# A change to a kernel

A Trainium2 kernel in Tile for eight cores. Each change is traced through the code before it is run; then its result is given, and at the end why.

## The inputs

From the reference program:

~~~python
D_MODEL = 1024
BATCH = 1
SEQ = 256
DEPTH = 2
BLOCK = 128
EPS = 1e-6
ROPE_BASE = 10000.0
MLA_HEADS = 8
MLA_NOPE = 64
MLA_ROPE = 32
MLA_V = 64
MLA_Q_RANK = 384
MLA_KV_RANK = 256
RET_HEADS = 8
RET_DK = 64
RET_DV = 128
SWA_HEADS = 16
SWA_KV_HEADS = 2
SWA_DIM = 64
WINDOW = 128
SB_HEADS = 8
SB_DIM = 64
D_FF = 3584
N_EXPERTS = 8
TOP_K = 2
MOE_BLOCK = 256
AB_SPLITS = (MLA_Q_RANK, MLA_KV_RANK, MLA_ROPE, RET_HEADS * RET_DK, RET_HEADS * RET_DK, RET_HEADS * RET_DV, RET_HEADS * RET_DV)
AB_IN = sum(AB_SPLITS)
AB_MIX = MLA_HEADS * MLA_V + RET_HEADS * RET_DV
CD_SPLITS = (SWA_HEADS * SWA_DIM, SWA_KV_HEADS * SWA_DIM, SWA_KV_HEADS * SWA_DIM, SB_HEADS * SB_DIM, SB_HEADS * SB_DIM, SB_HEADS * SB_DIM)
CD_IN = sum(CD_SPLITS)
CD_MIX = SWA_HEADS * SWA_DIM + SB_HEADS * SB_DIM
kernel_name = "hybrid_mla_retention_swa_stickbreak_moe"
_drawn_inputs = setup_float32
def setup_float32(seed: int = 0) -> dict:
    key = jax.random.key(0)
    ks = iter(jax.random.split(key, 32))
    NE = (DEPTH + 1) // 2
    NO = DEPTH // 2
    def w(shape, fan_in):
        return jax.random.normal(next(ks), shape, jnp.float32) * (fan_in ** -0.5)
    def gain(shape):
        return 1.0 + 0.02 * jax.random.normal(next(ks), shape, jnp.float32)
    return {
        'x': jax.random.normal(next(ks), (BATCH, SEQ, D_MODEL), jnp.float32),
        'ab_norm': gain((NE, D_MODEL)),
        'ab_w_in': w((NE, D_MODEL, AB_IN), D_MODEL),
        'mla_q_norm': gain((NE, MLA_Q_RANK)),
        'mla_w_uq': w((NE, MLA_Q_RANK, MLA_HEADS * (MLA_NOPE + MLA_ROPE)), MLA_Q_RANK),
        'mla_kv_norm': gain((NE, MLA_KV_RANK)),
        'mla_w_ukv': w((NE, MLA_KV_RANK, MLA_HEADS * (MLA_NOPE + MLA_V)), MLA_KV_RANK),
        'ret_gn': gain((NE, RET_HEADS * RET_DV)),
        'ab_w_out': w((NE, AB_MIX, D_MODEL), AB_MIX),
        'ffn_norm': gain((NE, D_MODEL)),
        'ffn_w_gate': w((NE, D_MODEL, D_FF), D_MODEL),
        'ffn_w_up': w((NE, D_MODEL, D_FF), D_MODEL),
        'ffn_w_down': w((NE, D_FF, D_MODEL), D_FF),
        'cd_norm': gain((NO, D_MODEL)),
        'cd_w_in': w((NO, D_MODEL, CD_IN), D_MODEL),
        'swa_sinks': 0.5 * jax.random.normal(next(ks), (NO, SWA_HEADS), jnp.float32),
        'cd_w_out': w((NO, CD_MIX, D_MODEL), CD_MIX),
        'moe_norm': gain((NO, D_MODEL)),
        'moe_router': w((NO, D_MODEL, N_EXPERTS), D_MODEL),
        'moe_w_gate': w((NO, N_EXPERTS, D_MODEL, D_FF), D_MODEL),
        'moe_w_up': w((NO, N_EXPERTS, D_MODEL, D_FF), D_MODEL),
        'moe_w_down': w((NO, N_EXPERTS, D_FF, D_MODEL), D_FF),
        'final_norm': gain((D_MODEL,)),
    }
def setup_float32(seed=0):
    import zlib
    import numpy as np
    out = dict(_drawn_inputs(seed))
    spreads = {}
    factors = {'mla_q_norm': 8.0,
     'mla_kv_norm': 3.275,
     'ret_gn': 3.955,
     'cd_norm': 3.147,
     'swa_sinks': 26.665,
     'final_norm': 7.989,
     'ffn_norm': 3.0,
     'moe_norm': 4.513}
    for name, (base, spread) in spreads.items():
        noise = np.random.default_rng([zlib.crc32(name.encode()), seed]).standard_normal(out[name].shape)
        drawn = base * np.exp(spread * noise) if base else spread * noise
        out[name] = __import__('jax').numpy.asarray(drawn.astype(out[name].dtype))
    for name, factor in factors.items():
        out[name] = (out[name] * factor).astype(out[name].dtype)
    return out
def setup_inputs():
    return {k: jnp.asarray(v).astype(jnp.bfloat16) for k, v in setup_float32(0).items()}
~~~

## The kernel

This version passes the check below. Parts that the changes do not touch are left out, as marked.

~~~python
import numpy as np
from concourse import mybir
import concourse.bass as bass
BF = mybir.dt.bfloat16
F16 = mybir.dt.float16
F32 = mybir.dt.float32
I32 = mybir.dt.int32
ALU = mybir.AluOpType
ACT = mybir.ActivationFunctionType
AX = mybir.AxisListType
ALL8 = ("core_a", "core_b", "hbm")
EPS = 1e-6
G8 = [list(range(8))]
NOSYNC = mybir.DependencyInfo(mybir.DependencyClass.NoSync, mybir.DependencyReason.DATA)
SYNC = mybir.DependencyInfo(mybir.DependencyClass.Sync, mybir.DependencyReason.DATA)
def input_shard_spec():
    col = (None, None, ALL8)
    return {
        "mla_w_uq": col,
        "mla_w_ukv": col,
        "ret_gn": (None, ALL8),
        "ffn_norm": (None, ALL8),
# ... lines 23 to 33 left out
def _tables():
    import ml_dtypes
    t = np.arange(256, dtype=np.float32)
    def cs(half):
        inv = (10000.0 ** (-np.arange(half, dtype=np.float32) / half)).astype(np.float32)
        a = t[None, :] * inv[:, None]
        return np.cos(a), np.sin(a)
# ... lines 41 to 48 left out
    iota = np.broadcast_to(np.arange(256.0)[None, :], (128, 256))
# ... lines 50 to 68 left out
    D = np.zeros((8, 128, 512), np.float32)
# ... lines 70 to 81 left out
def kernel(tc, ins, outs, dbg=None):
    nc = tc.nc
    out = outs[0]
    V, S, T, P, Y = nc.vector, nc.scalar, nc.tensor, nc.gpsimd, nc.sync
# ... lines 86 to 91 left out
    def dump(name, ap):
        if dbg is not None:
            dbg(name, ap)
    from contextlib import ExitStack
    es = ExitStack()
    ET = mybir.EngineType
# ... lines 98 to 100 left out
    ap_ = es.enter_context(tc.sbuf_pool(name="acts", bufs=1))
    wk = es.enter_context(tc.sbuf_pool(name="work", bufs=2))
    pp = es.enter_context(tc.psum_pool(name="ps", bufs=8))
    def ps(shape, dt=F32, nm="ps"):
        return pp.tile(shape, dt, name=nm, tag="ps")
    def wt(shape, dt=BF, nm="w"):
        return wp.tile(shape, dt, name=nm, tag="w")
    NLE, SIL = "natural_log_exp_and_others", "silu_and_others"
    def warm(n_):
        w_ = ps([128, 512], nm="warm")
        for _ in range(n_):
            T.matmul(w_[:], zt[:, 0:128], zt[:], start=True, stop=True)
    def table(n_):
        S.preload_act_table_set(n_)
    zt = cp.tile([128, 512], BF, name="zt")
    V.memset(zt[:], 0.0)
    x_sb = ap_.tile([128, 2, 1024], BF, name="x_sb", tag="x")
# ... lines 118 to 120 left out
    B = cp.tile([128, 1024], BF, name="B")
    idb, strictT, dist, causal = B[:, 0:128], B[:, 128:256], B[:, 256:640], B[:, 640:768]
    usel, onesb = B[:, 768:896], B[:, 896:1024]
    S.dma_start(out=B[:, 0:128], in_=tB[:, 0:128])
    Gab = ap_.tile([1, 1024], BF, name="Gab", tag="act")
    S.dma_start(out=Gab[:], in_=ins["ab_norm"][0:1, :])
    Gq = ap_.tile([1, 672], BF, name="Gq", tag="bqk")
    S.dma_start(out=Gq[:, 0:384], in_=ins["mla_q_norm"][0:1, :])
    S.dma_start(out=Gq[:, 384:640], in_=ins["mla_kv_norm"][0:1, :])
    Gown = cp.tile([1, 384], BF, name="Gown")
# ... lines 131 to 137 left out
    C = cp.tile([128, 384], F32, name="C")
    P.memset(B[:, 896:1024], 1.0)
    P.memset(C[:, 256:384], -1.0)
    P.tensor_copy(out=C[:, 0:128], in_=B[:, 0:128])
# ... lines 142 to 144 left out
    wuq = cp.tile([84, 5, 96], BF, name="wuq")
    wukv = cp.tile([84, 4, 128], BF, name="wukv")
# ... lines 147 to 156 left out
    A = cp.tile([128, 1232], F16, name="A")
    Y.dma_start(out=A[:], in_=tA[:, :])
    id16, cosr, sinr, csm, iota = A[:, 0:128], A[:, 128:384], A[:, 384:640], A[:, 640:896], A[:, 896:1152]
    selm, msk = A[0:84, 1152:1216], A[0:84, 1216:1232].rearrange("p (r c) -> p r c", r=8)
    Dt = cp.tile([128, 2, 256], F16, name="Dt")
    PC = cp.tile([128, 20], F32, name="PC")
    gnb = cp.tile([128, 128], BF, name="gnb")
    xo = cp.tile([128, 2, 128], BF, name="xo")
    sink = cp.tile([128, 2], BF, name="sink")
    rtr = cp.tile([128, 8], BF, name="rtr")
    ones_bf = cp.tile([128, 1], BF, name="ones_bf")
    P.memset(ones_bf[:], 1.0)
    epst = cp.tile([128, 1], F32, name="epst")
    P.memset(epst[:], EPS)
    ones32 = cp.tile([128, 1], F32, name="ones32")
# ... lines 172 to 180 left out
    jobs = []
    def job(dst, src_):
        jobs.append((dst, src_))
    job(wvg[:, :, 0:128], win[:, :, bass.ds(pid * 128 + 1696, 128)])
# ... lines 185 to 197 left out
    for w_, n_ in ((wfg, "ffn_w_gate"), (wfu, "ffn_w_up")):
# ... lines 199 to 226 left out
    wd = [ins["moe_w_down"][0, e_].rearrange("(m p) f -> p m f", p=128) for e_ in range(2)]
    def down_tile(nm, m0, cuts, f0, f1):
        a = wt([128, cuts[-1], f1 - f0], nm=nm)
        for a0, a1 in zip(cuts, cuts[1:]):
            e_, r_ = divmod(m0 + a0, 14)
            job(a[:, a0:a1, :], wd[e_][:, r_:r_ + a1 - a0, f0:f1])
        return a
# ... lines 234 to 238 left out
    mark = cp.tile([1, 16], F32, name="mark")
    mark_i = [0]
    def set_gate():
        m_ = P.memset(mark[:, mark_i[0]:mark_i[0] + 1], 0.0)
        mark_i[0] += 1
        tc.add_manual_dep(m_.ins, cc.last_trigger.ins.name, NOSYNC, reason="marks the trigger's issue")
        gate[0] = m_
    def issue(n, to=None):
        for _ in range(to - cur[0] if to is not None else n):
            if cur[0] >= len(jobs):
                return
            d_, s_ = jobs[cur[0]]
            cur[0] += 1
            ld = Y.dma_start(out=d_, in_=s_)
            if gate[0] is not None:
                tc.add_manual_dep(ld.ins, gate[0].ins.name, SYNC, reason="load after exchange")
    bA = ap_.tile([128, 8, 256], F16, name="bA")
    bB = ap_.tile([128, 8, 256], F16, name="bB")
    R1 = ap_.tile([128, 7168], BF, name="R1")
    lat = bA[0:84]
    hA = [bA, bA]
    hT = bA[:].rearrange("p r (a b) -> p r a b", a=2)
    h3T = ap_.tile([128, 8, 32], F16, name="h3T")
    sA = [ap_.tile([128, 8, 2], F32, name=f"sA{i}") for i in range(2)]
    rA = ap_.tile([128, 8, 18], F32, name="rA")
# ... lines 264 to 266 left out
    actm = R1[:].rearrange("p (m f) -> p m f", m=28)
    bufs = [bA, bB, h3T, *sA, rA, R1]
    cc = es.enter_context(tc.collective(replica_groups=G8, shared_outs=[b[:] for b in bufs], sems=22))
    sem_i = [0]
    def gather(dst, src):
        s = cc.sems[sem_i[0]]
        sem_i[0] += 1
        n = cc.remote_dma_broadcast_einops(dst[:], src, remote_sem=s, repeat="R p f -> S p R f")
        cc.wait_inc(s, n, acquire=[dst[:]])
    def a2a(dst, src):
        s = cc.sems[sem_i[0]]
        sem_i[0] += 1
        n = cc.remote_dma_broadcast_einops(dst[:], src, remote_sem=s, rearrange="R p S f -> S p R f")
        cc.wait_inc(s, n, acquire=[dst[:]])
    def pow_rs(dst, src, n, scale=None):
        S.activation(out=dst, in_=src, func=ACT.Ln, scale=1.0 / n if scale is None else scale, bias=epst[0:dst.shape[0], 0:1])
        S.activation(out=dst, in_=dst, func=ACT.Exp, scale=-0.5)
# ... lines 284 to 287 left out
    gab32 = cp.tile([128, 8], F32, name="gab32")
    V.tensor_copy(out=gab32[:], in_=pgab[:])
    ssx = ap_.tile([128, 2], F32, name="ssx")
    junk = ap_.tile([128, 1024], BF, name="junk", tag="junk")
    for j in range(2):
        S.activation(out=junk[:], in_=x_sb[:, j, :], func=ACT.Square, accum_out=ssx[:, j:j + 1])
    r0 = ap_.tile([128, 2], F32, name="r0")
    pow_rs(r0[:], ssx[:], 1024)
    xT = ap_.tile([128, 8, 256], F16, name="xT", tag="t2")
    ptx = [ps([128, 2, 256], BF, "ptx") for _ in range(4)]
    pl = ps([84, 256], nm="pl")
    def lat_mm(k):
        T.matmul(pl[:], wlat[:, k, :], xT[:, k, :], start=k == 0, stop=k == 7)
# ... lines 301 to 314 left out
    lmine = ap_.tile([84, 256], F16, name="lmine")
# ... lines 316 to 320 left out
    P.tensor_scalar(out=uneg, in0=strictT, scalar1=-1.0, scalar2=None, op0=ALU.max)
    P.tensor_scalar(out=usel, in0=uneg, scalar1=1.0, scalar2=None, op0=ALU.add)
    P.tensor_scalar(out=causal, in0=usel, scalar1=-1e30, scalar2=None, op0=ALU.mult)
# ... lines 324 to 329 left out
    wqs = ap_.tile([128, 8, 128], BF, name="wqs", tag="e5")
# ... lines 331 to 338 left out
    gq32 = cp.tile([84, 8], F32, name="gq32")
    V.tensor_copy(out=gq32[:], in_=pgq[:])
    WQ = ap_.tile([84, 5, 128], F16, name="WQ", tag="f1")
    WK = ap_.tile([84, 4, 128], F16, name="WK", tag="f2")
    WV = ap_.tile([84, 4, 64], F16, name="WV")
    P.memset(WK[:, 0:3, 64:128], 0.0)
    V.tensor_tensor(out=WQ[:, :, 0:96], in0=wuq[:], in1=gq32[:, 0:5].unsqueeze(2).broadcast_to([84, 5, 96]), op=ALU.mult)
    S.activation(out=WQ[:, :, 96:112], in_=WQ[:, :, 80:96], func=ACT.Copy)
    S.activation(out=WQ[:, :, 112:128], in_=WQ[:, :, 64:80], func=ACT.Copy)
    V.tensor_tensor(out=WK[:, :, 0:64], in0=wukv[:, :, 0:64], in1=gq32[:, 4:8].unsqueeze(2).broadcast_to([84, 4, 64]), op=ALU.mult)
    V.tensor_tensor(out=WV[:], in0=wukv[:, :, 64:128], in1=gq32[:, 4:8].unsqueeze(2).broadcast_to([84, 4, 64]), op=ALU.mult)
    P.tensor_copy(out=WK[:, 3, 64:128], in_=selm)
    r0q = ap_.tile([128, 2], F32, name="r0q")
    V.tensor_tensor(out=r0q[:], in0=r0[:], in1=r0[:], op=ALU.mult)
    r0n = ap_.tile([128, 2, 2], F32, name="r0n")
    V.tensor_scalar(out=r0n[:, :, 0], in0=r0q[:], scalar1=1.0 / 384, scalar2=None, op0=ALU.mult)
    V.tensor_scalar(out=r0n[:, :, 1], in0=r0q[:], scalar1=1.0 / 256, scalar2=None, op0=ALU.mult)
    r0m = ap_.tile([128, 2], F32, name="r0m")
    V.tensor_scalar(out=r0m[:], in0=r0[:], scalar1=-1.0, scalar2=None, op0=ALU.mult)
# ... lines 358 to 360 left out
    t1 = wk.tile([128, 256], F32, name="t1", tag="t1")
    t2 = wk.tile([128, 256], F32, name="t2", tag="t2")
    V.tensor_tensor(out=t1[:], in0=pqk[:, 0, :], in1=cosr, op=ALU.mult)
    sql = ap_.tile([84, 8, 256], BF, name="sql", tag="t1")
    S.activation(out=sql[:, 0:3, :], in_=lat[:, 0:3, :], func=ACT.Square)
    V.tensor_tensor(out=sql[:, 3:8, :], in0=lat[:, 3:8, :], in1=lat[:, 3:8, :], op=ALU.mult)
# ... lines 367 to 376 left out
    qT = ap_.tile([96, 256], F16, name="qT", tag="f8")
    kT = ap_.tile([96, 256], F16, name="kT", tag="f9")
    sc = float(96 ** -0.5)
    u1 = wk.tile([128, 256], F32, name="u1", tag="t1")
    u2 = wk.tile([128, 256], F32, name="u2", tag="t2")
    V.tensor_tensor(out=u1[64:128, :], in0=pQ[64:128, :], in1=csm[64:128, :], op=ALU.mult)
    msr = ap_.tile([128, 2, 2], F32, name="msr")
    V.tensor_tensor(out=msr[:], in0=pst[:], in1=r0n[:], op=ALU.mult)
    rqk = ap_.tile([128, 2, 2], F32, name="rqk")
    pow_rs(rqk[:], msr[:], 1)
    S.activation(out=qT[0:64, :], in_=pQ[0:64, :], func=ACT.Copy)
    csr = ap_.tile([128, 256], F32, name="csr", tag="e1")
    V.tensor_tensor(out=csr[64:128, :], in0=csm[64:128, :], in1=pb0[64:128, :], op=ALU.mult)
    V.tensor_tensor(out=rqk[:], in0=rqk[:], in1=r0[:].unsqueeze(2).broadcast_to([128, 2, 2]), op=ALU.mult)
    rkh = ap_.tile([128, 2], BF, name="rkh")
    rkl = ap_.tile([128, 2], BF, name="rkl")
    V.tensor_copy(out=rkh[:], in_=rqk[:, :, 1])
    V.tensor_tensor(out=rkl[:], in0=rqk[:, :, 1], in1=rkh[:], op=ALU.subtract)
# ... lines 395 to 398 left out
    V.tensor_tensor(out=u2[64:128, :], in0=pK[64:128, :], in1=csr[64:128, :], op=ALU.mult)
    kbs = ap_.tile([64, 256], F32, name="kbs", tag="e4")
    S.activation(out=kbs[:], in_=pbk[:], func=ACT.Copy)
    V.tensor_tensor(out=qT[64:96, :], in0=u1[64:96, :], in1=u1[96:128, :], op=ALU.add)
    V.tensor_tensor(out=kT[64:96, :], in0=u2[64:96, :], in1=u2[96:128, :], op=ALU.add)
    rqs = ap_.tile([128, 2], F32, name="rqs")
    V.tensor_tensor(out=kT[0:64, :], in0=pK[0:64, :], in1=kbs[:], op=ALU.mult)
    V.tensor_scalar(out=rqs[:], in0=rqk[:, :, 0], scalar1=sc, scalar2=None, op0=ALU.mult)
    V.tensor_tensor(out=t2[:], in0=pqk[:, 1, :], in1=sinr, op=ALU.mult)
    QT = ap_.tile([64, 256], F16, name="QT", tag="f5")
    KT = ap_.tile([64, 256], F16, name="KT", tag="f6")
    P.tensor_tensor(out=QT[:], in0=t1[0:64, :], in1=t2[0:64, :], op=ALU.add)
    P.tensor_tensor(out=KT[:], in0=t1[64:128, :], in1=t2[64:128, :], op=ALU.add)
# ... lines 412 to 414 left out
    Vm = ap_.tile([128, 2, 64], F16, name="Vm", tag="f10")
# ... lines 416 to 422 left out
    Vr = ap_.tile([128, 2, 128], F16, name="Vr", tag="f4")
    sg = ap_.tile([128, 2, 128], F32, name="sg", tag="e3")
    eg = ap_.tile([128, 2, 128], F32, name="eg", tag="e2")
# ... lines 426 to 435 left out
    mx = ap_.tile([128, 2], F32, name="mx")
    sm = ap_.tile([128, 2], F32, name="sm")
    p16 = [wk.tile([128, 256], F16, name="p16", tag="p16s") for _ in range(2)]
    S.activation(out=eg[:, 0, :], in_=pv[0][:, 128:256], func=ACT.Exp, scale=r0m[:, 0:1])
    S.activation(out=Vr[:, 0, :], in_=pv[0][:, 0:128], func=ACT.Copy, scale=r0q[:, 0:1])
    for j in range(2):
        n = 128 * (j + 1)
        V.tensor_reduce(out=mx[:, j:j + 1], in_=pS[j][:, 0:n], axis=AX.X, op=ALU.max, negate=True)
        V.tensor_tensor(out=mx[:, j:j + 1], in0=mx[:, j:j + 1], in1=rqs[:, j:j + 1], op=ALU.mult)
        S.activation(out=p16[j][:, 0:n], in_=pS[j][:, 0:n], func=ACT.Exp, bias=mx[:, j:j + 1], scale=rqs[:, j:j + 1], accum_out=sm[:, j:j + 1])
    for j in range(2):
        S.activation(out=Vm[:, j, :], in_=pvm[:, j, :], func=ACT.Copy, scale=rqk[:, j, 1:2])
    S.activation(out=eg[:, 1, :], in_=pv[1][:, 128:256], func=ACT.Exp, scale=r0m[:, 1:2])
    S.activation(out=Vr[:, 1, :], in_=pv[1][:, 0:128], func=ACT.Copy, scale=r0q[:, 1:2])
    P.tensor_scalar(out=eg[:], in0=eg[:], scalar1=1e30, scalar2=1.0, op0=ALU.min, op1=ALU.add)
    A0 = ap_.tile([128, 2, 256], F16, name="A0", tag="f3")
    PT = ap_.tile([128, 3, 128], F16, name="PT", tag="f11")
# ... lines 453 to 455 left out
        V.reciprocal(out=sm[:, j:j + 1], in_=sm[:, j:j + 1])
        V.tensor_scalar(out=p16[j][:, 0:n], in0=p16[j][:, 0:n], scalar1=sm[:, j:j + 1], scalar2=None, op0=ALU.mult)
# ... lines 458 to 461 left out
    V.tensor_copy(out=PT[:], in_=pPT[:])
    V.tensor_tensor(out=A0[:, 1, 128:256], in0=pa[:, 256:384], in1=Dt[:, 1, 128:256], op=ALU.mult)
    S.activation(out=eg[:], in_=eg[:], func=ACT.Ln)
    S.activation(out=eg[:], in_=eg[:], func=ACT.Exp, scale=-1.0)
# ... lines 466 to 468 left out
    mmla = ap_.tile([64, 256], F16, name="mmla", tag="f12")
# ... lines 470 to 473 left out
    gown32 = cp.tile([128, 3], F32, name="gown32")
    V.tensor_copy(out=gown32[:], in_=pgo[:])
    hres = ap_.tile([128, 256], F32, name="hres")
    hrg = ap_.tile([128, 256], F32, name="hrg", tag="hrg")
# ... lines 478 to 480 left out
    po4 = []
    def out_parts(first, w_, mix, js=(0, 1)):
        for j in js:
            for q in range(2):
                if first:
                    po4.append(ps([128, 4, 128], nm="po4"))
                for d in range(4):
                    c0 = 128 * (4 * q + d)
                    T.matmul(po4[2 * j + q][:, d, :], w_[:, c0:c0 + 128], mix[:, 128 * j:128 * j + 128],
                             start=first and d == 0, stop=not first, skip_group_check=True)
    out_parts(True, woA, mmla[:])
    dump("mmla", mmla)
    mret = ap_.tile([128, 256], F16, name="mret", tag="f7")
# ... lines 494 to 497 left out
    st = wk.tile([128, 2, 6], F32, name="st", tag="st")
    mv = wk.tile([128, 2, 2], F32, name="mv", tag="mv")
    rs_ = wk.tile([128, 2], F32, name="rs_", tag="rs_")
# ... lines 501 to 510 left out
    for j in range(2):
        yn = wk.tile([128, 128], F32, name="yn", tag="yn")
        V.tensor_scalar(out=yn[:], in0=po[:, j, :], scalar1=mv[:, j, 0:1], scalar2=rs_[:, j:j + 1], op0=ALU.subtract, op1=ALU.mult)
        y16 = wk.tile([128, 128], F16, name="y16", tag="y16")
# ... lines 515 to 518 left out
    def reduce_parts(parts):
        sd = ap_.tile([128, 8, 256], F16, name="sd", tag="x")
        for j in range(2):
            sl_ = slice(128 * j, 128 * j + 128)
            V.tensor_copy(out=sd[:, 0:4, sl_], in_=parts[2 * j][:])
            e_ = S.activation(out=sd[:, 4:8, sl_], in_=parts[2 * j + 1][:], func=ACT.Copy)
            a2a(bB[:, :, sl_], sd[:, :, sl_])
    def sum_parts(idx, between=None):
        pr = ps([128, 256], nm="pr")
        hg = wk.tile([128, 256], F16, name="hg", tag="hg")
# ... lines 529 to 540 left out
    def sums(idx, src, between=None):
        sq = wk.tile([128, 256], BF, name="sq", tag="sqh")
        S.activation(out=sq[:], in_=src, func=ACT.Square)
        if between is not None:
            between()
        p_ = ps([128, 2], nm="pss")
        for j in range(2):
            T.matmul(p_[:, j:j + 1], sq[:, 128 * j:128 * j + 128], ones_bf[:], start=True, stop=True)
        s_ = wk.tile([128, 2], F32, name="s_", tag="s_")
        e_ = V.tensor_copy(out=s_[:], in_=p_[:])
        gather(sA[idx], s_[:])
        set_gate()
    def get_r(idx, sdst):
        r = ap_.tile([128, 2], F32, name=f"r{idx}")
        V.tensor_reduce(out=r[:], in_=sdst[:].rearrange("p r j -> p j r"), axis=AX.X, op=ALU.add)
        pow_rs(r[:], r[:], 1024)
        return r
    def bcast(cols):
        hi = wk.tile([128, 2], BF, name="bhi", tag="bhi")
        lo_ = wk.tile([128, 2], BF, name="blo", tag="blo")
        V.tensor_copy(out=hi[:], in_=cols[:])
        V.tensor_tensor(out=lo_[:], in0=cols[:], in1=hi[:], op=ALU.subtract)
        p_ = ps([128, 256], nm="pbc")
        for j in range(2):
            T.matmul(p_[:, 128 * j:128 * j + 128], hi[:, j:j + 1].broadcast_to([128, 128]), idb, start=True, stop=False)
            T.matmul(p_[:, 128 * j:128 * j + 128], lo_[:, j:j + 1].broadcast_to([128, 128]), idb, start=False, stop=True)
        o = ap_.tile([128, 256], F32, name="rb", tag="rb")
        S.activation(out=o[:], in_=p_[:], func=ACT.Copy)
        return o
# ... lines 570 to 580 left out
    act = ap_.tile([112, 4, 256], F16, name="act", tag="act")
    pgs = []
    def ffn_mm(m):
        two = []
        for w_ in (wfg, wfu):
            pg = ps([112, 256], nm="pg")
            for k in range(8):
                T.matmul(pg[:], w_[:, k, 112 * m:112 * m + 112], hA[0][:, k, :], start=k == 0, stop=k == 7)
            two.append(pg)
        pgs.append(two)
# ... lines 591 to 594 left out
    for m in range(4):
# ... lines 596 to 598 left out
        gu = wk.tile([128, 2, 256], F32, name="gu", tag="gu")
        sl = wk.tile([128, 256], F32, name="sl", tag="t1")
# ... lines 601 to 614 left out
    sink32 = cp.tile([128, 2], F32, name="sink32")
    V.tensor_copy(out=sink32[:], in_=sink[:])
    rtr32 = cp.tile([128, 8], F32, name="rtr32")
    V.tensor_copy(out=rtr32[:], in_=rtr[:])
    rtrg = cp.tile([128, 8], F32, name="rtrg")
    V.tensor_scalar(out=rtrg[:], in0=rtr32[:], scalar1=gown32[:, 2:3], scalar2=None, op0=ALU.mult)
    sl32 = ap_.tile([128, 2, 128], F32, name="sl32", tag="e3")
    slh = ap_.tile([128, 2, 128], F16, name="slh", tag="f9")
    sll = ap_.tile([128, 2, 128], F16, name="sll", tag="f10")
# ... lines 624 to 632 left out
    pvc = ps([128, 2, 128], nm="pvc")
    def proj(dst, c0, c1, j):
        for k in range(8):
            T.matmul(dst, wc[:, k, c0:c1], h2[:, k, 128 * j:128 * j + 128], start=k == 0, stop=k == 7)
    def proj_rest(j, sq_done=False):
        sl_ = slice(128 * j, 128 * j + 128)
        if not sq_done:
            proj(pj[0][:, sl_], 0, 128, j)
        proj(pj[1][:, sl_], 256, 384, j)
        for k in range(8):
            T.matmul(pvc[:, j, :], h2[:, k, sl_], wc[:, k, 384:512], start=k == 0, stop=k == 7)
# ... lines 644 to 654 left out
    bqk = ap_.tile([64, 2, 256], F16, name="bqk", tag="bqk")
    sqT = ap_.tile([128, 256], F16, name="sqT", tag="f8")
    skT = ap_.tile([128, 256], F16, name="skT", tag="f4")
    Vc = ap_.tile([128, 2, 128], F16, name="Vc", tag="f7")
# ... lines 659 to 664 left out
    def sb_scores(p_, last):
        T.matmul(p_[:, 0:256], bqk[:, 1, 0:128], bqk[:, 0, :], start=True, stop=False, skip_group_check=True)
        T.matmul(p_[:, 256:384], bqk[:, 1, 128:256], bqk[:, 0, 128:256], start=False, stop=False, skip_group_check=True)
        T.matmul(p_[:, 0:128], idb, strictT, start=False, stop=last, skip_group_check=True)
        T.matmul(p_[:, 256:384], idb, strictT, start=False, stop=last, skip_group_check=True)
    pz = ps([128, 384], nm="pz")
    sb_scores(pz, True)
    ab = ap_.tile([128, 384], F32, name="ab", tag="e1")
    sp = ap_.tile([128, 384], F32, name="sp", tag="e2")
# ... lines 674 to 684 left out
    mx3 = ap_.tile([128, 2, 3], F32, name="mx3")
    nm_ = ap_.tile([128, 2, 2], F32, name="nm_")
    den = ap_.tile([128, 2, 2], F32, name="den")
    es_ = ap_.tile([128, 2, 2], F32, name="es_")
    pw16 = [wk.tile([128, 384], F16, name="pw16", tag="pw16") for _ in range(2)]
    def swa_max(hh):
        V.tensor_reduce(out=mx3[:, hh, :], in_=pSw[hh][:].rearrange("p (a b) -> p a b", a=3), axis=AX.X, op=ALU.max)
        V.tensor_tensor(out=mx3[:, hh, 1:2], in0=mx3[:, hh, 1:2], in1=mx3[:, hh, 2:3], op=ALU.max)
        V.tensor_scalar(out=nm_[:, hh, :], in0=mx3[:, hh, 0:2], scalar1=sink32[:, hh:hh + 1], scalar2=-1.0, op0=ALU.max, op1=ALU.mult)
    def swa_exp(hh):
        S.activation(out=pw16[hh][:, 0:128], in_=pSw[hh][:, 0:128], func=ACT.Exp, bias=nm_[:, hh, 0:1], accum_out=den[:, hh, 0:1])
        S.activation(out=pw16[hh][:, 128:384], in_=pSw[hh][:, 128:384], func=ACT.Exp, bias=nm_[:, hh, 1:2], accum_out=den[:, hh, 1:2])
        S.activation(out=es_[:, hh, :], in_=nm_[:, hh, :], func=ACT.Exp, bias=sink32[:, hh:hh + 1])
    def swa_norm(hh):
        V.tensor_tensor(out=den[:, hh, :], in0=den[:, hh, :], in1=es_[:, hh, :], op=ALU.add)
        V.reciprocal(out=den[:, hh, :], in_=den[:, hh, :])
        V.tensor_scalar(out=pw16[hh][:, 0:128], in0=pw16[hh][:, 0:128], scalar1=den[:, hh, 0:1], scalar2=None, op0=ALU.mult)
        V.tensor_scalar(out=pw16[hh][:, 128:384], in0=pw16[hh][:, 128:384], scalar1=den[:, hh, 1:2], scalar2=None, op0=ALU.mult)
# ... lines 703 to 713 left out
    aT = ap_.tile([128, 384], F16, name="aT", tag="f2")
# ... lines 715 to 718 left out
    PT2 = [wk.tile([128, 384], F16, name="PT2", tag="PT2") for _ in range(2)]
# ... lines 720 to 728 left out
    msb = ap_.tile([64, 256], F16, name="msb", tag="f5")
    mswa = ap_.tile([128, 256], F16, name="mswa", tag="f6")
    pO2 = ps([128, 256], nm="pOw")
    def swa_pv(hh):
        hs = slice(64 * hh, 64 * hh + 64)
        T.matmul(pO2[hs, :], Vc[:, 0, 0:64], PT2[hh][:, 0:256], start=True, stop=False, skip_group_check=True)
        T.matmul(pO2[hs, 128:256], Vc[:, 1, 0:64], PT2[hh][:, 256:384], start=False, stop=True, skip_group_check=True)
# ... lines 736 to 755 left out
    sq = wk.tile([128, 256], F32, name="sq3", tag="t2")
    S.activation(out=sq[:], in_=hres[:], func=ACT.Square)
    hg = wk.tile([128, 256], F16, name="hg3", tag="hg")
    V.tensor_scalar(out=hg[:], in0=hres[:], scalar1=gown32[:, 2:3], scalar2=None, op0=ALU.mult)
    lgm = ap_.tile([128, 18], F32, name="lgm")
# ... lines 761 to 769 left out
    htok = ap_.tile([128, 256], F16, name="htok", tag="f11")
    V.tensor_copy(out=htok[:], in_=ptk[:])
    gather(bA, htok[:])
    h16 = ap_.tile([128, 256], F16, name="h16", tag="f12")
# ... lines 774 to 783 left out
    lg = ap_.tile([128, 18], F32, name="lg")
    V.tensor_reduce(out=lg[:], in_=rA[:].rearrange("p r f -> p f r"), axis=AX.X, op=ALU.add)
    lgv = lg[:, 0:16].rearrange("p (a b) -> p a b", a=2)
    m8 = wk.tile([128, 2, 8], F32, name="m8", tag="m8")
    own = wk.tile([128, 2, 2, 8], F32, name="own", tag="own")
    lo = wk.tile([128, 2, 2], F32, name="lo", tag="lo")
    sel = ap_.tile([128, 2, 2], BF, name="sel")
    r3 = ap_.tile([128, 2], F32, name="r3")
    pow_rs(r3[:], lg[:, 16:18], 1024)
    V.tensor_tensor(out=own[:], in0=lgv.unsqueeze(1).broadcast_to([128, 2, 2, 8]),
                    in1=PC[:, 4:20].rearrange("p (e x) -> p e x", e=2).unsqueeze(2).broadcast_to([128, 2, 2, 8]), op=ALU.mult)
    V.tensor_reduce(out=lo[:], in_=own[:], axis=AX.X, op=ALU.add)
    for j in range(2):
        V.max(out=m8[:, j, :], in_=lgv[:, j, :])
    V.tensor_tensor(out=sel[:], in0=lo[:], in1=m8[:, :, 1].unsqueeze(1).broadcast_to([128, 2, 2]), op=ALU.is_ge)
    ppos = pgx[0][:, 0, 0:6]
    T.matmul(ppos[:, 0:4], usel, sel[:].rearrange("p e j -> p (e j)"), start=True, stop=True)
    T.matmul(ppos[:, 0:4].rearrange("p (e j) -> p e j", e=2)[:, :, 1], onesb, sel[:, :, 0], start=False, stop=True, skip_group_check=True)
    T.matmul(ppos[:, 4:6], onesb, sel[:, :, 0], start=False, stop=False, skip_group_check=True)
    T.matmul(ppos[:, 4:6], onesb, sel[:, :, 1], start=False, stop=True, skip_group_check=True)
    warm(2)
    sel32 = ap_.tile([128, 2, 2], F32, name="sel32")
    V.tensor_copy(out=sel32[:], in_=sel[:])
    cnt = ap_.tile([1, 4], I32, name="cnt")
    big = wk.tile([1, 4], F32, name="big", tag="big")
    pos = ap_.tile([128, 6], F32, name="pos")
    V.tensor_copy(out=pos[:], in_=ppos)
    V.tensor_scalar(out=cnt[:, 0:2], in0=ppos[0:1, 4:6], scalar1=1.0, scalar2=None, op0=ALU.max)
    P.tensor_scalar(out=big[:, 0:2], in0=pos[0:1, 4:6], scalar1=128.5, scalar2=255.0, op0=ALU.is_ge, op1=ALU.mult)
    P.tensor_scalar(out=cnt[:, 2:4], in0=big[:, 0:2], scalar1=1.0, scalar2=None, op0=ALU.add)
    gt = ap_.tile([128, 2, 2], F32, name="gt")
    e1 = wk.tile([128, 2, 2], F32, name="e1", tag="e1")
    e2 = wk.tile([128, 2], F32, name="e2", tag="e2")
    def over_e(a_):
        return a_.unsqueeze(1).broadcast_to([128, 2, 2])
    P.tensor_tensor(out=e1[:], in0=lo[:], in1=over_e(m8[:, :, 0]), op=ALU.subtract)
    P.tensor_tensor(out=e2[:], in0=m8[:, :, 1], in1=m8[:, :, 0], op=ALU.subtract)
    P.tensor_tensor(out=e1[:], in0=e1[:], in1=over_e(r3[:]), op=ALU.mult)
    P.tensor_scalar(out=e1[:], in0=e1[:], scalar1=0.0, scalar2=None, op0=ALU.min)
    P.tensor_tensor(out=e2[:], in0=e2[:], in1=r3[:], op=ALU.mult)
    Pm = ap_.tile([128, 2, 2, 256], BF, name="Pm", tag="e5")
    def onehot(e_):
        for j in range(2):
            V.tensor_scalar(out=Pm[:, e_, j, :], in0=iota, scalar1=pos[:, 2 * e_ + j:2 * e_ + j + 1], scalar2=sel32[:, e_, j:j + 1], op0=ALU.is_equal, op1=ALU.mult)
    onehot(0)
    for hh in range(2):
        S.activation(out=hT[:, 4 * hh:4 * hh + 4, 1, :], in_=hT[:, 4 * hh:4 * hh + 4, 1, :], func=ACT.Copy, scale=r3[:, 1:2])
        V.tensor_scalar(out=hT[:, 4 * hh:4 * hh + 4, 0, :], in0=hT[:, 4 * hh:4 * hh + 4, 0, :], scalar1=r3[:, 0:1], scalar2=None, op0=ALU.mult)
    sr, sr3, srB = [None, None], [None, None], [None, None]
    def count_reg(e_):
        nreg = T.value_load(cnt[0:1, e_:e_ + 1], min_val=1, max_val=256)
        sr[e_] = T.shape_register(e_)
        T.move_shape([sr[e_]], shapes=[[(1, nreg)]])
    count_reg(0)
    warm(2)
    S.activation(out=e1[:], in_=e1[:], func=ACT.Exp)
    S.activation(out=e2[:], in_=e2[:], func=ACT.Exp)
    xg = [ap_.tile([128, 8, 256], BF, name=f"xg{e_}", tag=("t1", "xg1")[e_]) for e_ in range(2)]
    def gather_tokens(e_, k2, t_):
        for a in range(2):
            k = 2 * k2 + a
            for j in range(2):
                T.matmul(t_[:, a, :].shape_from_register(sr[e_]), hT[:, k, j, :], Pm[:, e_, j, :].shape_from_register(sr[e_]), start=j == 0, stop=j == 1)
        if k2 % 2:
            V.tensor_copy(out=xg[e_][:, 2 * k2:2 * k2 + 2, :], in_=t_[:])
        else:
            S.activation(out=xg[e_][:, 2 * k2:2 * k2 + 2, :], in_=t_[:], func=ACT.Copy)
    for k2, t_ in enumerate(pgu):
        gather_tokens(0, k2, t_)
    table(SIL)
    onehot(1)
    V.tensor_scalar(out=e2[:], in0=e2[:], scalar1=1.0, scalar2=None, op0=ALU.add)
    V.reciprocal(out=e2[:], in_=e2[:])
    V.tensor_tensor(out=gt[:], in0=e1[:], in1=over_e(e2[:]), op=ALU.mult)
    V.tensor_tensor(out=gt[:], in0=gt[:], in1=sel32[:], op=ALU.mult)
    gthl = ap_.tile([128, 2, 2, 2], BF, name="gthl")
    V.tensor_copy(out=gthl[:, :, :, 0], in_=gt[:])
    V.tensor_tensor(out=gthl[:, :, :, 1], in0=gt[:], in1=gthl[:, :, :, 0], op=ALU.subtract)
    Sc = ap_.tile([128, 2, 2, 256], BF, name="Sc", tag="f3")
    Gf = ap_.tile([1, 1024], BF, name="Gf", tag="act")
    S.dma_start(out=Gf[:], in_=ins["final_norm"][:].rearrange("(o f) -> o f", o=1))
    gsl = ap_.tile([128, 2, 2], F32, name="gsl")
    gfin32 = cp.tile([128, 8], F32, name="gfin32")
    ysl = [ap_.tile([128, 2, 1024], F16, name="ysl", tag="x")[:], bA[:].rearrange("p (a b) t -> p a (b t)", a=2)]
    P.memset(ysl[0][:, 1], 0.0)
    for m in range(28):
        e_ = m // 14
        pg = pgu[m % 4]
        for a, w_ in enumerate((mg, mu)):
            for k in range(8):
                T.matmul(pg[:, a, :].shape_from_register(sr[e_]), w_[m // 4][:, k, 128 * (m % 4):128 * (m % 4) + 128],
# ... lines 875 to 889 left out
        sl = wk.tile([128, 256], F32, name="slm", tag="t2")
        S.activation(out=sl[:], in_=pg[:, 0, :], func=ACT.Silu)
        V.tensor_tensor(out=actm[:, m, :], in0=sl[:], in1=pg[:, 1, :], op=ALU.mult)
        if m in (4, 6, 8, 10):
            gather_tokens(1, m // 2 - 2, pgx[m // 2 % 2])
        if m == 12:
            P.memset(ysl[1][:, 1], 0.0)
        if m in (16, 17):
            S.activation(out=Sc[:, m - 16], in_=pSc[:, m - 16], func=ACT.Copy)
        if m == 18:
            V.tensor_reduce(out=gsl[:].rearrange("p e s -> p (e s)"), in_=pgs_[:, 0:8].rearrange("p (a b) -> p a b", a=4), axis=AX.X, op=ALU.add)
            V.tensor_copy(out=gfin32[:], in_=pgs_[:, 8:16])
    table(NLE)
    sdh_ = ap_.tile([128, 2048], F16, name="sdh", tag="t2")
    sdh = [sdh_[:, 0:1536].rearrange("p (s k t) -> p s k t", s=8, k=6), sdh_[:, 1536:2048].rearrange("p (s k t) -> p s k t", s=8, k=2)]
    py = [[ps([128, 2, 256], nm="py") for _ in range(3)] for _ in range(2)]
    pdo = [ps([128, 256], nm="pdo") for _ in range(2)]
    pyt = [ps([128, 768], F16, "pyt") for _ in range(2)]
    pdo2 = ps([128, 2, 256], nm="pdo2")
    pso_ = [ps([128, 2, 256], nm="pso") for _ in range(2)]
    pr = ps([128, 256], nm="pr2")
    y16 = [ap_.tile([128, 6, 256], F16, name=f"y16m{e_}", tag=("t1", "xg1")[e_]) for e_ in range(2)]
    def scatter(dst, k):
        for e_ in range(2):
            T.matmul(dst, ysl[e_][:, 0, 128 * k:128 * k + 128], Sc[:, e_, 0, :], start=e_ == 0, stop=False, skip_group_check=True)
        for e_ in range(2):
            T.matmul(dst.shape_from_register(sr3[e_]), ysl[e_][:, 1, 128 * k:128 * k + 128], Sc[:, e_, 1, :].shape_from_register(sr3[e_]), start=False, stop=e_ == 1, skip_group_check=True)
    def slots_out(e_):
        for st in range(2):
            for k in range(6):
                T.transpose(pyt[st][:, 128 * k:128 * k + 128], y16[e_][:, k, 128 * st:128 * st + 128], id16)
        V.tensor_scalar(out=ysl[e_][:, 0, 0:768], in0=pyt[0][:], scalar1=gsl[:, e_, 0:1], scalar2=None, op0=ALU.mult)
        S.activation(out=ysl[e_][:, 1, 0:768], in_=pyt[1][:], func=ACT.Copy, scale=gsl[:, e_, 1:2])
    for e_ in range(2):
        for t_ in py[e_]:
            T.matmul(t_[:], zt[:, 0:128], zt[:], start=True, stop=False, skip_group_check=True)
        for m in range(14 * e_, 14 * e_ + 14):
            for k in range(6):
                T.matmul(py[e_][k // 2][:, k % 2, :].shape_from_register(sr[e_]), md[m // 5][:, m % 5, 128 * k:128 * k + 128],
                         actm[:, m, :].shape_from_register(sr[e_]), start=False, stop=m % 14 == 13, skip_group_check=True)
            if m == 20:
                for i_ in range(2):
                    wreg3 = T.value_load(cnt[0:1, 2 + i_:3 + i_], min_val=1, max_val=256)
                    sr3[i_] = T.shape_register(2 + i_)
                    T.move_shape([sr3[i_]], shapes=[[(1, wreg3)]])
                    wregB = S.value_load(cnt[0:1, 2 + i_:3 + i_], min_val=1, max_val=256)
                    srB[i_] = S.shape_register(i_)
                    S.move_shape([srB[i_]], shapes=[[(1, wregB)]])
                slots_out(0)
            if m == 22:
                T.matmul(pdo2[:], zt[:, 0:128], zt[:], start=True, stop=False, skip_group_check=True)
        V.tensor_copy(out=y16[e_][:, 0:2, :], in_=py[e_][0][:])
        S.activation(out=y16[e_][:, 2:4, :], in_=py[e_][1][:], func=ACT.Copy)
        V.tensor_copy(out=y16[e_][:, 4, :], in_=py[e_][2][:, 0, :])
        S.activation(out=y16[e_][:, 5, :], in_=py[e_][2][:, 1, :], func=ACT.Copy)
    for m in range(28):
        e_ = m // 14
        w_ = mdb[m // 16][:, m % 16, :]
        T.matmul(pdo[e_][:], actm[:, m, 0:128], w_, start=m % 14 == 0, stop=m % 14 == 13, skip_group_check=True)
        T.matmul(pdo2[:, e_, :].shape_from_register(sr3[e_]), actm[:, m, 128:256], w_.shape_from_register(sr3[e_]), start=False, stop=m % 14 == 13, skip_group_check=True)
        if m == 7:
            slots_out(1)
        if m == 15:
            V.tensor_scalar(out=ysl[0][:, 0, 768:1024], in0=pdo[0][:], scalar1=gsl[:, 0, 0:1], scalar2=None, op0=ALU.mult)
        if m == 15:
            for h_ in range(3):
                pso = pso_[h_ % 2]
                for a in range(2):
                    scatter(pso[:, a, :], 2 * h_ + a)
                dst = sdh[0][:, :, 2 * h_:2 * h_ + 2, :]
                src_ = pso[:].rearrange("p k (s t) -> p s k t", s=8)
                if h_ == 1:
                    S.activation(out=dst, in_=src_, func=ACT.Copy)
                else:
                    V.tensor_copy(out=dst, in_=src_)
            a2a(rcm[0], sdh[0].rearrange("p s k t -> p s (k t)"))
    T.matmul(pr[:], id16, h3T[:].rearrange("p k t -> p (k t)"), start=True, stop=False, skip_group_check=True)
    V.tensor_scalar(out=ysl[1][:, 0, 768:1024], in0=pdo[1][:], scalar1=gsl[:, 1, 0:1], scalar2=None, op0=ALU.mult)
    for e_ in range(2):
        S.activation(out=ysl[e_][:, 1, 768:1024].shape_from_register(srB[e_]), in_=pdo2[:, e_, :].shape_from_register(srB[e_]), func=ACT.Copy, scale=gsl[:, e_, 1:2])
    sqf = wk.tile([128, 256], BF, name="sqf", tag="sqh")
    og = ap_.tile([128, 2, 4, 32], F16, name="og")
    def og_part(b0, b1):
        V.tensor_tensor(out=og[:, :, b0:b1, :].rearrange("p a b t -> p b a t"), in0=pr[:, 64 * b0:64 * b1].rearrange("p (b a t) -> p b a t", a=2, t=32),
                        in1=gfin32[:, 2 * b0:2 * b1].rearrange("p (b a) -> p b a", a=2).unsqueeze(3).broadcast_to([128, b1 - b0, 2, 32]), op=ALU.mult)
    for a in range(2):
        pso = ps([128, 256], nm="pso")
        scatter(pso[:], 6 + a)
        dst = sdh[1][:, :, a, :]
        src_ = pso[:].rearrange("p (s t) -> p s t", s=8)
        if a:
            S.activation(out=dst, in_=src_, func=ACT.Copy)
        else:
            V.tensor_copy(out=dst, in_=src_)
    a2a(rcm[1], sdh[1].rearrange("p s k t -> p s (k t)"))
    for r in range(8):
        T.matmul(pr[:, 0:192], id16, rcm[0][:, r, :], start=False, stop=r == 7, skip_group_check=True)
    S.activation(out=sqf[:, 0:192], in_=pr[:, 0:192], func=ACT.Square)
    og_part(0, 3)
# ... lines 989 to 996 left out
    r4 = ap_.tile([128, 1], F32, name="r4")
# ... lines 998 to 1001 left out
    ob = ap_.tile([128, 256], BF, name="ob")
# ... lines 1003 to 1010 left out
~~~

## The check

Each version is built for the chip and then run in the instruction-level simulator with its race detector on. The run must end, and the outputs must be finite and agree with the reference within bounds. A version can fail by a data race, a semaphore race, a deadlock, NaN or inf, wrong values, a read of memory that it has not written, or a refusal by the build. The simulator fills memory that was never written with NaN and refuses most reads of bytes that still belong to an earlier tile. Tile gives a tile its slot at its first write; tiles of one tag take their slots in the order in which the code first writes them, while other ready work may be reordered; a deadlock over slots is found when the kernel is built.

## Change 1, to the kernel above

~~~diff
--- before.py
+++ after.py
@@ -805,12 +805,14 @@
     sel32 = ap_.tile([128, 2, 2], F32, name="sel32")
     V.tensor_copy(out=sel32[:], in_=sel[:])
     cnt = ap_.tile([1, 4], I32, name="cnt")
-    big = wk.tile([1, 4], F32, name="big", tag="big")
     pos = ap_.tile([128, 6], F32, name="pos")
     V.tensor_copy(out=pos[:], in_=ppos)
     V.tensor_scalar(out=cnt[:, 0:2], in0=ppos[0:1, 4:6], scalar1=1.0, scalar2=None, op0=ALU.max)
-    P.tensor_scalar(out=big[:, 0:2], in0=pos[0:1, 4:6], scalar1=128.5, scalar2=255.0, op0=ALU.is_ge, op1=ALU.mult)
-    P.tensor_scalar(out=cnt[:, 2:4], in0=big[:, 0:2], scalar1=1.0, scalar2=None, op0=ALU.add)
+    Pm = ap_.tile([128, 2, 2, 256], BF, name="Pm", tag="e5")
+    def onehot(e_, eng):
+        for j in range(2):
+            eng.tensor_scalar(out=Pm[:, e_, j, :], in0=iota, scalar1=pos[:, 2 * e_ + j:2 * e_ + j + 1], scalar2=sel32[:, e_, j:j + 1], op0=ALU.is_equal, op1=ALU.mult)
+    onehot(0, P)
     gt = ap_.tile([128, 2, 2], F32, name="gt")
     e1 = wk.tile([128, 2, 2], F32, name="e1", tag="e1")
     e2 = wk.tile([128, 2], F32, name="e2", tag="e2")
@@ -821,37 +823,48 @@
     P.tensor_tensor(out=e1[:], in0=e1[:], in1=over_e(r3[:]), op=ALU.mult)
     P.tensor_scalar(out=e1[:], in0=e1[:], scalar1=0.0, scalar2=None, op0=ALU.min)
     P.tensor_tensor(out=e2[:], in0=e2[:], in1=r3[:], op=ALU.mult)
-    Pm = ap_.tile([128, 2, 2, 256], BF, name="Pm", tag="e5")
-    def onehot(e_):
+    big = wk.tile([1, 2], F32, name="big", tag="big")
+    P.tensor_tensor(out=big[:, 0:1], in0=pos[0:1, 4:5], in1=pos[0:1, 5:6], op=ALU.max)
+    P.tensor_scalar(out=big[:, 1:2], in0=big[:, 0:1], scalar1=128.5, scalar2=255.0, op0=ALU.is_ge, op1=ALU.mult)
+    P.tensor_scalar(out=cnt[:, 2:3], in0=big[:, 1:2], scalar1=1.0, scalar2=None, op0=ALU.add)
+    cregA = S.value_load(cnt[0:1, 0:1], min_val=1, max_val=256)
+    srC = S.shape_register(1)
+    S.move_shape([srC], shapes=[[(1, cregA)]])
+    for hh in range(2):
         for j in range(2):
-            V.tensor_scalar(out=Pm[:, e_, j, :], in0=iota, scalar1=pos[:, 2 * e_ + j:2 * e_ + j + 1], scalar2=sel32[:, e_, j:j + 1], op0=ALU.is_equal, op1=ALU.mult)
-    onehot(0)
-    for hh in range(2):
-        S.activation(out=hT[:, 4 * hh:4 * hh + 4, 1, :], in_=hT[:, 4 * hh:4 * hh + 4, 1, :], func=ACT.Copy, scale=r3[:, 1:2])
-        V.tensor_scalar(out=hT[:, 4 * hh:4 * hh + 4, 0, :], in0=hT[:, 4 * hh:4 * hh + 4, 0, :], scalar1=r3[:, 0:1], scalar2=None, op0=ALU.mult)
-    sr, sr3, srB = [None, None], [None, None], [None, None]
+            if (hh, j) == (0, 0):
+                S.activation(out=hT[:, 0:4, 0, :], in_=hT[:, 0:4, 0, :], func=ACT.Copy, scale=r3[:, 0:1])
+            else:
+                V.tensor_scalar(out=hT[:, 4 * hh:4 * hh + 4, j, :], in0=hT[:, 4 * hh:4 * hh + 4, j, :], scalar1=r3[:, j:j + 1], scalar2=None, op0=ALU.mult)
+    sr = [None, None]
     def count_reg(e_):
         nreg = T.value_load(cnt[0:1, e_:e_ + 1], min_val=1, max_val=256)
         sr[e_] = T.shape_register(e_)
         T.move_shape([sr[e_]], shapes=[[(1, nreg)]])
     count_reg(0)
     warm(2)
-    S.activation(out=e1[:], in_=e1[:], func=ACT.Exp)
-    S.activation(out=e2[:], in_=e2[:], func=ACT.Exp)
     xg = [ap_.tile([128, 8, 256], BF, name=f"xg{e_}", tag=("t1", "xg1")[e_]) for e_ in range(2)]
     def gather_tokens(e_, k2, t_):
         for a in range(2):
             k = 2 * k2 + a
             for j in range(2):
                 T.matmul(t_[:, a, :].shape_from_register(sr[e_]), hT[:, k, j, :], Pm[:, e_, j, :].shape_from_register(sr[e_]), start=j == 0, stop=j == 1)
-        if k2 % 2:
+        if e_ == 0 and k2 != 1:
+            for a in range(2):
+                S.activation(out=xg[0][:, 2 * k2 + a, :].shape_from_register(srC), in_=t_[:, a, :].shape_from_register(srC), func=ACT.Copy)
+        elif k2 % 2:
             V.tensor_copy(out=xg[e_][:, 2 * k2:2 * k2 + 2, :], in_=t_[:])
         else:
             S.activation(out=xg[e_][:, 2 * k2:2 * k2 + 2, :], in_=t_[:], func=ACT.Copy)
     for k2, t_ in enumerate(pgu):
         gather_tokens(0, k2, t_)
+    wreg3 = T.value_load(cnt[0:1, 2:3], min_val=1, max_val=256)
+    sr3 = T.shape_register(2)
+    T.move_shape([sr3], shapes=[[(1, wreg3)]])
+    S.activation(out=e1[:], in_=e1[:], func=ACT.Exp)
+    S.activation(out=e2[:], in_=e2[:], func=ACT.Exp)
     table(SIL)
-    onehot(1)
+    onehot(1, V)
     V.tensor_scalar(out=e2[:], in0=e2[:], scalar1=1.0, scalar2=None, op0=ALU.add)
     V.reciprocal(out=e2[:], in_=e2[:])
     V.tensor_tensor(out=gt[:], in0=e1[:], in1=over_e(e2[:]), op=ALU.mult)
@@ -900,20 +913,25 @@
             V.tensor_reduce(out=gsl[:].rearrange("p e s -> p (e s)"), in_=pgs_[:, 0:8].rearrange("p (a b) -> p a b", a=4), axis=AX.X, op=ALU.add)
             V.tensor_copy(out=gfin32[:], in_=pgs_[:, 8:16])
     table(NLE)
+    wregB = S.value_load(cnt[0:1, 2:3], min_val=1, max_val=256)
+    srB = S.shape_register(0)
+    S.move_shape([srB], shapes=[[(1, wregB)]])
     sdh_ = ap_.tile([128, 2048], F16, name="sdh", tag="t2")
     sdh = [sdh_[:, 0:1536].rearrange("p (s k t) -> p s k t", s=8, k=6), sdh_[:, 1536:2048].rearrange("p (s k t) -> p s k t", s=8, k=2)]
     py = [[ps([128, 2, 256], nm="py") for _ in range(3)] for _ in range(2)]
-    pdo = [ps([128, 256], nm="pdo") for _ in range(2)]
+    pyb = ps([128, 2, 256], nm="pyb")
+    pdo = ps([128, 256], nm="pdo")
     pyt = [ps([128, 768], F16, "pyt") for _ in range(2)]
-    pdo2 = ps([128, 2, 256], nm="pdo2")
+    pdo2 = ps([128, 256], nm="pdo2")
     pso_ = [ps([128, 2, 256], nm="pso") for _ in range(2)]
     pr = ps([128, 256], nm="pr2")
+    y16b = ap_.tile([128, 2, 256], F16, name="y16b", tag="f1")
     y16 = [ap_.tile([128, 6, 256], F16, name=f"y16m{e_}", tag=("t1", "xg1")[e_]) for e_ in range(2)]
     def scatter(dst, k):
         for e_ in range(2):
             T.matmul(dst, ysl[e_][:, 0, 128 * k:128 * k + 128], Sc[:, e_, 0, :], start=e_ == 0, stop=False, skip_group_check=True)
         for e_ in range(2):
-            T.matmul(dst.shape_from_register(sr3[e_]), ysl[e_][:, 1, 128 * k:128 * k + 128], Sc[:, e_, 1, :].shape_from_register(sr3[e_]), start=False, stop=e_ == 1, skip_group_check=True)
+            T.matmul(dst.shape_from_register(sr3), ysl[e_][:, 1, 128 * k:128 * k + 128], Sc[:, e_, 1, :].shape_from_register(sr3), start=False, stop=e_ == 1, skip_group_check=True)
     def slots_out(e_):
         for st in range(2):
             for k in range(6):
@@ -928,16 +946,9 @@
                 T.matmul(py[e_][k // 2][:, k % 2, :].shape_from_register(sr[e_]), md[m // 5][:, m % 5, 128 * k:128 * k + 128],
                          actm[:, m, :].shape_from_register(sr[e_]), start=False, stop=m % 14 == 13, skip_group_check=True)
             if m == 20:
-                for i_ in range(2):
-                    wreg3 = T.value_load(cnt[0:1, 2 + i_:3 + i_], min_val=1, max_val=256)
-                    sr3[i_] = T.shape_register(2 + i_)
-                    T.move_shape([sr3[i_]], shapes=[[(1, wreg3)]])
-                    wregB = S.value_load(cnt[0:1, 2 + i_:3 + i_], min_val=1, max_val=256)
-                    srB[i_] = S.shape_register(i_)
-                    S.move_shape([srB[i_]], shapes=[[(1, wregB)]])
                 slots_out(0)
             if m == 22:
-                T.matmul(pdo2[:], zt[:, 0:128], zt[:], start=True, stop=False, skip_group_check=True)
+                T.matmul(pdo2[:], zt[:, 0:128], zt[:, 0:256], start=True, stop=False, skip_group_check=True)
         V.tensor_copy(out=y16[e_][:, 0:2, :], in_=py[e_][0][:])
         S.activation(out=y16[e_][:, 2:4, :], in_=py[e_][1][:], func=ACT.Copy)
         V.tensor_copy(out=y16[e_][:, 4, :], in_=py[e_][2][:, 0, :])
@@ -945,12 +956,26 @@
     for m in range(28):
         e_ = m // 14
         w_ = mdb[m // 16][:, m % 16, :]
-        T.matmul(pdo[e_][:], actm[:, m, 0:128], w_, start=m % 14 == 0, stop=m % 14 == 13, skip_group_check=True)
-        T.matmul(pdo2[:, e_, :].shape_from_register(sr3[e_]), actm[:, m, 128:256], w_.shape_from_register(sr3[e_]), start=False, stop=m % 14 == 13, skip_group_check=True)
+        if e_ == 0:
+            if m == 0:
+                T.matmul(pyb[:], zt[:, 0:128], zt[:], start=True, stop=False, skip_group_check=True)
+            for k in range(2):
+                T.matmul(pyb[:, k, :].shape_from_register(sr[0]), w_[:, 128 * k:128 * k + 128], actm[:, m, :].shape_from_register(sr[0]),
+                         start=False, stop=m == 13, skip_group_check=True)
+        else:
+            T.matmul(pdo[:], actm[:, m, 0:128], w_, start=m == 14, stop=m == 27, skip_group_check=True)
+            T.matmul(pdo2[:].shape_from_register(sr3), actm[:, m, 128:256], w_.shape_from_register(sr3), start=False, stop=m == 27, skip_group_check=True)
+        if m == 13:
+            V.tensor_copy(out=y16b[:, 0, :], in_=pyb[:, 0, :])
+            S.activation(out=y16b[:, 1, :], in_=pyb[:, 1, :], func=ACT.Copy)
+        if m == 17:
+            for st in range(2):
+                for k in range(2):
+                    T.transpose(pyt[st][:, 128 * k:128 * k + 128], y16b[:, k, 128 * st:128 * st + 128], id16)
+            V.tensor_scalar(out=ysl[0][:, 0, 768:1024], in0=pyt[0][:, 0:256], scalar1=gsl[:, 0, 0:1], scalar2=None, op0=ALU.mult)
+            S.activation(out=ysl[0][:, 1, 768:1024], in_=pyt[1][:, 0:256], func=ACT.Copy, scale=gsl[:, 0, 1:2])
         if m == 7:
             slots_out(1)
-        if m == 15:
-            V.tensor_scalar(out=ysl[0][:, 0, 768:1024], in0=pdo[0][:], scalar1=gsl[:, 0, 0:1], scalar2=None, op0=ALU.mult)
         if m == 15:
             for h_ in range(3):
                 pso = pso_[h_ % 2]
@@ -964,9 +989,8 @@
                     V.tensor_copy(out=dst, in_=src_)
             a2a(rcm[0], sdh[0].rearrange("p s k t -> p s (k t)"))
     T.matmul(pr[:], id16, h3T[:].rearrange("p k t -> p (k t)"), start=True, stop=False, skip_group_check=True)
-    V.tensor_scalar(out=ysl[1][:, 0, 768:1024], in0=pdo[1][:], scalar1=gsl[:, 1, 0:1], scalar2=None, op0=ALU.mult)
-    for e_ in range(2):
-        S.activation(out=ysl[e_][:, 1, 768:1024].shape_from_register(srB[e_]), in_=pdo2[:, e_, :].shape_from_register(srB[e_]), func=ACT.Copy, scale=gsl[:, e_, 1:2])
+    V.tensor_scalar(out=ysl[1][:, 0, 768:1024], in0=pdo[:], scalar1=gsl[:, 1, 0:1], scalar2=None, op0=ALU.mult)
+    S.activation(out=ysl[1][:, 1, 768:1024].shape_from_register(srB), in_=pdo2[:].shape_from_register(srB), func=ACT.Copy, scale=gsl[:, 1, 1:2])
     sqf = wk.tile([128, 256], BF, name="sqf", tag="sqh")
     og = ap_.tile([128, 2, 4, 32], F16, name="og")
     def og_part(b0, b1):
~~~

### Trace

1. The hunks, in order.
- Hunk 1 (line 805): `big` moves down. `Pm` (tag e5) and `onehot` move up; `onehot` takes an engine, and `onehot(0, P)` runs on GpSimd.
- Hunk 2: `big` becomes [1,2] and takes the max of `pos[0:1,4:5]` and `pos[0:1,5:6]`. `cnt[:, 2:3]` holds a single flag. ScalarE loads `cnt[0:1, 0:1]` into `srC`, its shape register 1. The `hT` scaling is split differently. Three of the four `xg[0]` copies are cut to `srC` columns. `sr3` is loaded early on TensorE, and the two Exp move after the gather.
- Hunk 3: `srB` is loaded after `table(NLE)`. New `pyb` (PSUM) and `y16b` (tag f1); `pdo` is one tile and `pdo2` is [128,256]; `scatter` uses one `sr3`.
- Hunk 4: the register loads at m==20 go, and `pdo2` is zeroed with `zt[:, 0:256]`.
- Hunk 5: expert 0's last 256 features go through `pyb`, `y16b`, and transposes into `pyt` at m==17.
- Hunk 6: the final `ysl` writes cover expert 1 only.

2. Is the GpSimd onehot legal? It reads `iota` (SBUF), `pos` and `sel32`. `V.tensor_copy(out=pos[:], in_=ppos)` has already moved the counts out of PSUM, so GpSimd touches no PSUM, which the Trainium skill (PSUM page) forbids it. Both scalars are F32 [128,1]. Output j=0 is `Pm[:,0,0,:]`, j=1 is `Pm[:,0,1,:]`; expert 1 follows on V. `pos` index 2*0+1=1, then 2 and 3 for expert 1, matching the `(e j)` layout of `ppos`. `Pm` keeps its place behind `wqs` in tag e5 as far as printed.

3. Flag chain: `big[:,0:1]` = max of the two totals; `big[:,1:2]` = 0 or 255; `cnt[:,2:3]` = 1 or 256, in I32. Every `value_load` of the flag uses column 2. Column 3 is never written; is it read? The loads that used `2 + i_` are removed, and the remaining loads name 0:1, e_ and 2:3. No reader of column 3 remains.

4. `srC` and `sr[0]` both come from `cnt[0:1,0:1]`, which V clamps to at least 1. With count n, k2=0 writes `xg[0][:,0,0:n]` and `[:,1,0:n]`; k2=1 goes through V in full; k2=2 and 3 write rows 4 to 7 up to n. Columns n..255 of those six rows stay unwritten and belong to earlier t1 bytes. Who reads them? The gate/up matmul writes `pg[:, a, :].shape_from_register(sr[e_])`, n columns; its moving operand is left out (line 875), but an n-column output takes an n-column moving operand. No printed line reads `xg[0]` in full, and `y16m0` is the next t1 tile, written in full. For expert 1 the copy remains full.

5. `V.tensor_copy` for k2=1 reads all 256 columns of its PSUM tile, also beyond n. Are those written? The earlier version read the same columns of all four `pgu` tiles, and the matmuls into them are unaltered, so their writers are the same left-out lines.

6. `hT` scaling: (0,0) is S on `hT[:,0:4,0,:]` with `r3[:,0:1]`; V does (0,1), (1,0), (1,1) with `r3[:,j:j+1]`. All four quarters are covered once, each with its own column of r3. The gather matmuls read them after, and Tile tracks that dependency.

7. Exp after the gather: `e1`, `e2` are finished on GpSimd first, and `e2+1` on V comes after in program order. `table(SIL)` follows both Exp in the code. Should a preload move, the Trainium skill (ScalarE page) says the compiler places loads before an activation that needs one. Values stand.

8. Shared flag: can an expert with n≤128 go wrong when the other exceeds 128? Then sr3=256 and its second half is scattered in full. For expert 0, `py` and `pyb` were zeroed over all columns and accumulated only up to n, so slots 128..255 are 0. For expert 1, `pdo2` multiplies `actm[:, m, 128:256]`, whose columns beyond n come from `sl` times PSUM leftovers. `actm[:, m, :]` is written in full; the leftovers are earlier finite products, as they already were for slots n..255 with n between 129 and 255. `gsl` for an empty slot is 0 and `Sc` is 0 there. The product is 0. With flag 1 the scatter touches one column, with `Sc[:, e_, 1, :]` all zero since no position reaches 128. `ysl[1][:,1]` beyond the written column is the memset's 0.

9. PSUM slots, 8 in tag ps, in first-write order: py[0] three (slots 0-2), py[1] three (3-5), `pyt` two at m==20 (6-7). `pdo2` at m==22 takes a py[0] slot, freed by the copies emitted after e_=0. `pyb` at m=0 takes the second, `pdo` at m=14 the third. At m==15, `pso_[0]` and `pso_[1]` need two of py[1]'s slots, freed by the y16[1] copies. `pr` gets the third or `pyb`'s, released by the copies at m==13; the two late `pso` follow. Does any wait close a cycle? `pyt` now lives to m==17, but `pso_` and `pr` have four free slots without it: py[1]'s three and `pyb`'s. The two late `pso` come after m==17 in code, when `pyt` and others are released. No cycle.

10. `pyb` by hand: the zero matmul spans 512 F32 columns, exactly one 2 KiB bank, with start=True. Then m=0: k=0 uses `w_[:, 0:128]` into `pyb[:,0,0:n]`, k=1 uses `w_[:,128:256]`, both start=False, so they add where the bit is set. m=6: same with mdb[0] row 6. m=13 stops; index 13//16=0. The result is feature-major, features 768+128k+p by slot. `y16b` copies both halves in full, so every transposed element is written. V and S reading one bank: Tile serialises that pair.

11. Transposes at m==17: st=0 and 1, k=0 and 1, into `pyt[st][:, 128k:128k+128]` giving slot-major [128,256]. These overwrite columns that `slots_out(1)` read at m==7; Tile orders that WAR. F16 runs of 128 are even and 4-byte aligned, which the PSUM page asks of a 2-byte transpose. `ysl[0][:,0,768:1024]` and `[:,1,...]` get gsl[:,0,0:1] and [:,0,1:2], the same factors as before.

12. Does any scatter read `ysl[0][..,768:]` before m==17? At m==15 h_=0..2 gives k=0..5, i.e. columns 0..767. k=6 and 7 come after `pr`. The read follows the write in program order.

13. `y16b` is 1024 bytes in tag f1, where `WQ` takes 1280, so no growth. `WQ`'s last use is in the attention projections, long released. A left-out f1 user between them cannot be excluded, but none is printed.

14. Registers: S uses 1 (`srC`) then 0 (`srB`); T uses 0, 2, and 1 by the left-out `count_reg(1)`. Distinct. `pdo` starts at m==14 and stops at 27; `pdo2` is zeroed at m==22 over all 256 columns and read by ScalarE up to `srB`, the same flag as `sr3`. No semaphore or exchange was touched.

15. Weighing: no step ended in a fault. The riskiest new access is the partly written `xg[0]`; it closes on `sr[0]` and `srC` loading the same `cnt[0:1, 0:1]`, with the moving operand bound to the `sr[e_]` output shape. The residue is the builder's handling of shape registers on a left-out line. The forecast is a pass.

Verdict before the run: it passes the check (chance of passing: 85 in 100).

### Result

The version was refused by the build.

~~~text
AssertionError: tensor_tensor on nc.gpsimd: max with in0 dt.float32, in1 dt.float32 and out dt.float32 has no Pool-engine datapath: with a floating-point out the Pool engine runs only pow, or add, subtract and mult on floating-point inputs (neuron-cc: NCC_IBIR766 "the Pool engine only supports pow/add/subtract/mult for float TensorTensor", or NCC_IXCG966 / NCC_IXCG083 when in0 is a 32- or 64-bit integer); use nc.vector.tensor_tensor
~~~

## Trying a fix

The message refuses a `tensor_tensor` on GpSimd with op `max`, both inputs and the output `dt.float32`: with a float output the Pool engine has only pow, add, subtract and mult for that form. The line is hunk 2's `P.tensor_tensor(out=big[:, 0:1], in0=pos[0:1, 4:5], in1=pos[0:1, 5:6], op=ALU.max)`, since `big` and `pos` are F32. The earlier version compared each total by `P.tensor_scalar` and needed no maximum of two tensors. A repair can supply the same larger total to `big[:, 0:1]` on an engine that has the operation. VectorE has it, the message names it, and `pos` and `big` are in SBUF. The flag can stay shared and its two `tensor_scalar` steps stay on GpSimd. Every other printed `P.tensor_tensor` uses add, subtract or mult.

~~~diff
--- before.py
+++ after.py
@@ -825,5 +825,5 @@
     P.tensor_tensor(out=e2[:], in0=e2[:], in1=r3[:], op=ALU.mult)
     big = wk.tile([1, 2], F32, name="big", tag="big")
-    P.tensor_tensor(out=big[:, 0:1], in0=pos[0:1, 4:5], in1=pos[0:1, 5:6], op=ALU.max)
+    V.tensor_tensor(out=big[:, 0:1], in0=pos[0:1, 4:5], in1=pos[0:1, 5:6], op=ALU.max)
     P.tensor_scalar(out=big[:, 1:2], in0=big[:, 0:1], scalar1=128.5, scalar2=255.0, op0=ALU.is_ge, op1=ALU.mult)
     P.tensor_scalar(out=cnt[:, 2:3], in0=big[:, 1:2], scalar1=1.0, scalar2=None, op0=ALU.add)
~~~

The maximum now runs where the kernel already takes one, as in `swa_max`; both inputs start at partition 0, and Tile orders the GpSimd read of `big[:, 0:1]` after it. No tile, slot or count changes. What the refusal may have hidden is the GpSimd `is_equal` with two per-partition scalars in `onehot(0, P)`, the partly written `xg[0]`, and the new PSUM order around `pyb`. These look sound on the printed lines, so a pass is more likely than not. Chance of passing: 85 in 100.

The patched version passed the check.

The run confirms that the maximum on VectorE cures the fault and that `onehot(0, P)`, the partly written `xg[0]` and the PSUM order around `pyb` pass together; none was tested alone, and the patched version was not run on a chip. The shared flag stays. The patch gives up only the maximum's place on GpSimd: the flag chain now crosses from VectorE back to GpSimd. No other printed line needs mending.

## Why change 1 failed

The deciding rule comes from the message: an op has to be legal for the instruction form, the engine and the types of inputs and output together. For a floating-point `tensor_tensor`, GpSimd's list is short and the maximum of two tensors is not in it. Before the change these lines were protected because each count had its own flag, so nothing combined the two counts, and the flags were made by `P.tensor_scalar` alone.

On a chip. The build refuses this version, so no program exists and nothing reaches a chip.

The trace in hindsight. Step 3 went wrong. It wrote "`big[:,0:1]` = max of the two totals" and checked only the values and the column that is read, assuming that GpSimd can run the op. Step 2 tested the moved `onehot` on GpSimd for PSUM access, the type and shape of its scalars and its indices, and no step asked which ALU ops each instruction form takes on that engine.

The printed code gave a warning, not a proof. The maximum is the first of its kind among the printed `P.tensor_tensor` lines, while `ALU.max` on Pool appears there only in `P.tensor_scalar(out=uneg, ...)`, a different instruction. The exact list of permitted ops comes from the message.

Step 15's "no step ended in a fault" followed from the gap in step 3. The count arithmetic of step 3 for the flag, 1 or 256, holds, and the patched version keeps it.

To carry over. When a change adds a `tensor_tensor` on GpSimd with a float output, check its op against pow, add, subtract and mult, the last three on floating-point inputs; a `max` accepted there in `tensor_scalar` is no evidence for it in `tensor_tensor`.
